# A change to a kernel

A Trainium2 kernel in raw Bass. Each change is traced through the code before it is run; then its result is given, and at the end why.

## The inputs

From the reference program:

~~~python
D_MODEL = 1024
BATCH = 1
SEQ = 512
DEPTH = 2
HEAD_DIM = 64
ATTN_HQ = 8
ATTN_HKV = 2
ATTN_GROUP = ATTN_HQ // ATTN_HKV
WINDOW = 128
ATTN_BLOCK = 128
ROT_DIM = HEAD_DIM // 4
ROPE_THETA = 500000.0
DN_H = 4
DN_DK = 64
DN_DV = 64
DN_CONV = 4
DN_CHUNK = 64
CV_GROUPS = 4
CV_C = CV_GROUPS * HEAD_DIM
CV_K = 31
ATTN_QW = ATTN_HQ * HEAD_DIM
ATTN_KVW = ATTN_HKV * HEAD_DIM
DN_KW = DN_H * DN_DK
DN_VW = DN_H * DN_DV
D_MIX = ATTN_QW + DN_VW + CV_C
IN_SIZES = (ATTN_QW, ATTN_KVW, ATTN_KVW, DN_KW, DN_KW, DN_VW, DN_H, DN_H, DN_VW, 2 * CV_C)
N_IN = ATTN_QW + 2 * ATTN_KVW + 2 * DN_KW + 2 * DN_VW + 2 * DN_H + 2 * CV_C
D_FF = 2816
N_EXPERTS = 8
TOP_K = 2
D_FF_EXPERT = 1024
N_DENSE = (DEPTH + 1) // 2
N_MOE = DEPTH // 2
EPS = 1e-6
kernel_name = 'hymba_style_swa_deltanet_conformer_moe_adaln'
~~~

The reference program's inputs, by name, type and shape:

~~~text
x: float32 [1, 512, 1024]
c: float32 [1, 1024]
positions: int32 [1, 512]
ada_w: float32 [2, 2, 1024, 3072]
ada_b: float32 [2, 2, 3072]
norm_mix_g: float32 [2, 1024]
norm_ffn_g: float32 [2, 1024]
w_in: float32 [2, 1024, 2312]
attn_sinks: float32 [2, 8]
dn_conv_w: float32 [2, 4, 768]
dn_a_log: float32 [2, 4]
dn_dt_bias: float32 [2, 4]
dn_norm_g: float32 [2, 64]
cv_dw_w: float32 [2, 31, 256]
cv_dw_b: float32 [2, 256]
cv_ln_g: float32 [2, 256]
cv_ln_b: float32 [2, 256]
w_out: float32 [2, 1024, 1024]
ffn_w_gate: float32 [1, 1024, 2816]
ffn_w_up: float32 [1, 1024, 2816]
ffn_w_down: float32 [1, 2816, 1024]
router_w: float32 [1, 1024, 8]
router_b: float32 [1, 8]
moe_w_gate: float32 [1, 8, 1024, 1024]
moe_w_up: float32 [1, 8, 1024, 1024]
moe_w_down: float32 [1, 8, 1024, 1024]
final_norm_g: float32 [1024]
~~~

## The kernel

This version passes the check below. Parts that the changes do not touch are left out, as marked.

~~~python
import numpy as np
import concourse.bass as bass
from concourse import mybir
from contextlib import ExitStack
F32 = mybir.dt.float32
F32R = mybir.dt.float32r
I32 = mybir.dt.int32
ALU = mybir.AluOpType
ACT = mybir.ActivationFunctionType
AX = mybir.AxisListType
P = 128
D = 1024
S = 512
# ... lines 14 to 21 left out
CV_K = 31
# ... lines 23 to 42 left out
for _n, _w in (("adab", 96), ("ng", 4 * DC), ("fg", DC), ("c", DC), ("wba", DEPTH * DC * 8), ("dtb", DEPTH),
               ("alog", DEPTH), ("sink", DEPTH * 8), ("dconv", DEPTH * 6 * 4), ("dng", DEPTH),
               ("cconv", DEPTH * 2 * CV_K), ("cb", DEPTH * 2), ("lng", DEPTH * 2), ("lnb", DEPTH * 2),
# ... lines 46 to 68 left out
G_IN, G_GATE, G_FFN, G_END = 8, 12, 20, 48
# ... lines 70 to 72 left out
LANDED_BEFORE = 2 * [2 + (G_FFN - G_IN) // 2] + 2 * [2] + 2 * [G_END - G_FFN] + (RING - 6) * [0]
def slot_of(head):
    return head % 2 * 2 + head // 2
def constants():
# ... lines 77 to 113 left out
    for hp in range(2):
        for par in range(2):
            h = hp * 2 + par
            selg[4 + h, hp, par * 64:par * 64 + 64] = 1.0
            heads[par * 64:par * 64 + 64, hp, 4 + h] = 1.0
            heads[par * 64:par * 64 + 64, 2 + hp, h] = 1.0
# ... lines 120 to 145 left out
def trunk(nc, xT, consts, params, pos, ada, w8, w11, wm, outT):
    ctx = ExitStack()
    with ctx:
        def sb(name, shape, dt=F32, stack=ctx):
            return stack.enter_context(nc.sbuf_tensor(name, [P] + shape, dt))
        sems = {}
        def sem(name):
            if name not in sems:
                sems[name] = ctx.enter_context(nc.semaphore(name))
            return sems[name]
# ... lines 156 to 167 left out
        cosb = sb("cosb", [S])
        sinb = sb("sinb", [S])
# ... lines 170 to 176 left out
        with ExitStack() as room:
            sb("below", [6 * KD * P + 13 * 1024], stack=room)
            posi = sb("posi", [S], I32, stack=room)
            ang = sb("ang", [5, S], stack=room)
# ... lines 181 to 226 left out
        def adar(g):
            at = 5 + 2 * (g % 4) if g < G_IN else 13 + 2 * (g % 2)
            return scr[:, at * 1024:(at + 2) * 1024]
        def ada_landed(engine, g):
            if g < G_IN:
                engine.wait_ge(sem(f"landed{g % 4}"), 16 * (g // 4) + 16)
            else:
                engine.wait_ge(sem(f"landed{g % 2}"), 16 * (2 + (g - G_IN) // 2) + 16)
# ... lines 235 to 238 left out
        ps = ctx.enter_context(nc.psum_tensor("ps", [P, 8, 512], F32))
# ... lines 240 to 253 left out
        def four_banks():
            return ps[:, 2:6, :].rearrange("p b (v j) -> p (b v) j", j=128)
        def byhead(ap):
            return ap.rearrange("p (h m j) -> p h m j", h=4, m=4)
        def side(ap, n):
            return ap[:, n * S:(n + 1) * S]
# ... lines 260 to 262 left out
        TT, TC, EL, EA, XX, MT, QG, NP = (unit(n) for n in (3, 4, 5, 6, 6, 11, 12, 2))
        KGAT, VBKBG, UW = pairs(unit(7, 2)), pairs(unit(9, 2)), pairs(unit(0, 2))
        ST = unit(11)[:, 0:7 * 128].rearrange("p (n a j) -> p n a j", n=7, a=2)
        EX = [side(unit(3 + a // 2), a % 2).rearrange("p (c k) -> p c k", c=2) for a in range(4)]
        PT = [side(unit(9 + a // 2), a % 2).rearrange("p (c k q) -> p c k q", c=2, k=2) for a in range(4)]
        OSQ, ORMS, YD = unit(5), unit(6), unit(12)
        ZERO = unit(18)
        QT = [side(unit(19 + c // 2), c % 2) for c in range(4)]
        KT, VT = side(unit(21), 0), side(unit(21), 1)
        ON = side(unit(21), 1)
        UT, CY, ZT = unit(22), unit(23), unit(24)
        ROTT = side(unit(25), 0)
        VTOK = side(unit(25), 1).rearrange("p (n d) -> p n d", n=4)
        R8, LN8, G8, Z8, T8, X8 = (side(unit(n), a)[0:8] for n, a in ((24, 0), (24, 1), (25, 0), (25, 1), (23, 0), (22, 0)))
# ... lines 277 to 285 left out
        def tile_of(kind):
            if kind < K0:
                return QT[kind]
            return {K0: KT, V0: VT, CB: side(CY, 0), CB + 1: side(CY, 1), DZ: side(ZT, 0), DZ + 1: side(ZT, 1)}[kind]
        def conv_in(i):
            return VV[:, i - 4, :] if i >= 4 else QK[:, i // 2, i % 2, :]
        def by_pe(g):
            return g < G_IN and g % 2 == 1
        def summed(g):
            return g // 2 + 1 if g < G_IN else g + 1 - G_IN // 2
        LO_OF = [[6 * layer + at for at in (1, 3, 5, 6)] for layer in range(DEPTH)]
        block = ctx.enter_context(nc.Block())
        @block.sync
        def _(sp):
            def load_ada(g):
                if g == G_IN:
                    sp.wait_ge(sem("sincos"), 2)
                before = g - 4 if g < G_IN else g - 2
                if 0 <= before < G_IN and g < G_IN:
                    if by_pe(before):
                        sp.wait_ge(sem("ada_used"), before + 1)
                    else:
                        sp.wait_ge(sem("ada_acc"), summed(before))
                elif before >= G_IN:
                    sp.wait_ge(sem("ada_acc"), summed(before))
                ring = g % 4 if g < G_IN else g % 2
                sp.dma_start(adar(g), ada[g, :, :]).then_inc(sem(f"landed{ring}"), 16)
            def load_ada_half(g, half):
                if g == G_FFN:
                    sp.wait_ge(sem("ylo_ready"), 6)
                elif half == 0:
                    sp.wait_ge(sem("ada_hstep"), 7 * (g - 1 - G_FFN) + 4)
                else:
                    sp.wait_ge(sem("ada_acc"), summed(g - 1))
                sp.dma_start(adah[:, half, :], ada[g, :, half * 1024:half * 1024 + 1024])\
                    .then_inc(sem(f"landed{4 + half}"), 16)
            def load_tile(g):
                if g >= 2:
                    sp.wait_ge(sem("lo_ready"), g - 1)
                wide = T_DN0 <= g < T_DN0 + 16
                at = g if g < T_DN0 else g - 16
                for first in (T_IN[0], T_IN[1] - 16):
                    if first <= at < first + N_IN_TILES:
                        at = first + ORDER[at - first]
                        break
                src = w11[g - T_DN0, :, :] if wide else w8[at, :, :]
                width = KD * P if wide else DC * P
                sp.dma_start(raw[:, g % 2, 0:width], src).then_inc(sem(f"tile_in{g % 2}"), 16)
            sp.dma_start(par[:], params).then_inc(sem("par_in"), 16)
            sp.dma_start(posi[:], pos.partition_broadcast(P)).then_inc(sem("pos_in"), 16)
            load_ada(0)
            load_ada(1)
            sp.dma_start(cst[:], consts).then_inc(sem("cst_in"), 16)
            load_ada(2)
            load_ada(3)
            sp.dma_start(x[:], xT.rearrange("(c p) s -> p c s", p=P)).then_inc(sem("x_in"), 16)
            load_tile(0)
            load_tile(1)
            for g in range(4, G_IN):
                load_ada(g)
            for t in range(N_IN_TILES):
                load_tile(t + 2)
                if t == 0:
# ... lines 349 to 359 stand in the diff
            for i in range(FC):
                for j in range(2):
                    load_tile(T_GU0 + 2 * i + j + 2)
                    load_ada_half(G_FFN + i, j)
            for n in range(DC):
                for j in range(2):
                    load_tile(T_DN0 + 2 * n + j + 2)
                    if G_FFN + FC + n < G_END:
                        load_ada_half(G_FFN + FC + n, j)
            for g in range(T_IN[1] + 2, T_MOE + 2):
                load_tile(g)
            def load_moe(g, at):
                if g >= RING:
                    low_done(sp, g - RING)
                sp.dma_start(rawm_tile(g), wm[bass.ds(at, 1), :, g % 2 * 2 * S:(g % 2 + 1) * 2 * S]
                             .rearrange("a p n -> p (a n)")).then_inc(sem(f"landed{g % RING}"), 16)
            def load_slots(b):
                if b >= 2:
                    sp.wait_ge(sem("xt_done"), b - 1)
                sp.dma_start(xg[:, b % 2, :], xs[b * P:(b + 1) * P, :]).then_inc(sem(f"xg_in{b % 2}"), 16)
            def store_slots(b):
                sp.wait_ge(sem("y_ready"), b + 1)
                sp.dma_start(ys[b * P:(b + 1) * P, :], yb[:, b % 2, :]).then_inc(sem(f"y_out{b % 2}"), 16)
            sp.wait_ge(sem("ylo_ready"), 6 * DEPTH)
            for b in range(NB):
                if b < NE:
                    expert = b
                else:
                    if b == NE:
                        sp.wait_ge(sem("eb_ready"), 1)
                    expert = sp.value_load(ebi[0:1, b - NE:b - NE + 1], min_val=0, max_val=NE - 1)
                for t in range(NT):
                    if b == 0 and t == RING:
                        sp.wait_ge(sem("xs_done"), 8 * 16)
                        load_slots(0)
                        load_slots(1)
                    if b and t == 16 and b + 1 < NB:
                        load_slots(b + 1)
                    if b and t == 20:
                        store_slots(b - 1)
                    at = expert * NUN + t // 2
                    if not isinstance(at, int):
                        at = sp.snap(at, min_val=0, max_val=NE * NUN - 1)
                    load_moe(b * NT + t, at)
            store_slots(NB - 1)
            for c in range(4):
                sp.wait_ge(sem("out_ready"), c + 1)
                sp.dma_start(outT.rearrange("(n p) s -> p n s", p=P)[:, :, c * P:(c + 1) * P], x[:, :, c * P:(c + 1) * P])\
                    .then_inc(sem("stored"), 16)
            sp.wait_ge(sem("stored"), 4 * 16)
        @block.gpsimd
        def _(pool):
            for name in ("bank_free0", "bank_free1", "glo_ready"):
                pool.sem_inc(sem(name), 1)
            pool.memset(ZERO, 0.0).then_inc(sem("zeroed"), 1)
            two_pi = 2 * np.pi
            c1 = 6.28125
            c2 = float(np.float32(np.round((two_pi - c1) * 2 ** 17) / 2 ** 17))
# ... lines 418 to 426 left out
            turn(pool.tensor_copy(ang[:, 0, :], posi[:]))
            pool.wait_ge(sem("cst_in"), 16)
            turn(pool.tensor_scalar(ang[:, 0, :], ang[:, 0, :], C("invf"), None, ALU.mult))
            for n, shift in ((2, 0.0), (3, 0.25)):
                turn(pool.tensor_scalar(ang[:, 1, :], ang[:, 0, :], float(1 / two_pi), shift, ALU.mult, ALU.add))
                turn(pool.tensor_scalar(ang[:, 1, :], ang[:, 1, :], magic, None, ALU.add))
                turn(pool.tensor_scalar(ang[:, 1, :], ang[:, 1, :], magic, None, ALU.subtract))
                prev = ang[:, 0, :]
                for cc in (c1, c2, c3, c4):
                    turn(pool.tensor_scalar(ang[:, 4, :], ang[:, 1, :], -cc, None, ALU.mult))
                    turn(pool.tensor_tensor(ang[:, n, :], ang[:, 4, :], prev, ALU.add))
                    prev = ang[:, n, :]
                turn(pool.tensor_scalar(ang[:, n, :], ang[:, n, :], float(two_pi * shift), float(np.float32(3.1415925)),
                                        ALU.add, ALU.min))
                pool.tensor_scalar(ang[:, n, :], ang[:, n, :], -float(np.float32(3.1415925)), None, ALU.max)\
                    .then_inc(sem("ang_ready"), 1)
# ... lines 443 to 458 left out
        def _(pe):
# ... lines 460 to 496 left out
            for layer in range(DEPTH):
# ... lines 498 to 529 left out
                def columns():
# ... lines 531 to 536 left out
                    for hp in range(2):
                        ins = pe.matmul(ps[:, 7, 192 + 8 * hp:200 + 8 * hp], C("selg", 8)[:, hp * P:(hp + 1) * P],
# ... lines 539 to 552 left out
                def query_scale(hp):
                    pe.wait_ge(sem("ex8_ready"), v)
                    if hp:
                        pe.wait_ge(sem("qg_ready"), 2 * layer + 1)
                    pe.matmul(ps[:, 6, :], C("selg", 8)[:, hp * P:(hp + 1) * P], X8, start=True, stop=True)\
# ... lines 558 to 563 left out
                def feature_units():
                    for hp in range(2):
                        for m in range(4):
                            for cp in range(2):
                                for par in range(2):
                                    yield 2 * hp + par, 2 * m + cp, (2 * par + hp) * 4 + m, slice(64 * cp, 64 * cp + 64), \
# ... lines 570 to 609 left out
                def solve():
# ... lines 611 to 615 left out
                    ins.then_inc(sem("uw_done"), 1)
                def absorb():
                    pe.wait_ge(sem("uw_low"), v)
                    pe.wait_ge(sem("uw_high"), v)
                    for hd, m, cp, u, cr, pr in units():
                        at = hd // 2 * 8 + 4 * cp + m
                        ins = pe.matmul(ps[64 * (hd % 2):64 * (hd % 2) + 64, 2 + at // 4, at % 4 * 128:at % 4 * 128 + 128],
                                        UW[cr, u, 64:128], KGAT[cr, u, :], start=True, stop=True)
                    ins.then_inc(sem("wk_done"), 1)
                def scan_step(n):
                    cr = slice(64 * (n % 2), 64 * (n % 2) + 64)
                    if n == 0:
                        pe.wait_ge(sem("np_ready"), v)
                        pe.wait_ge(sem("r_ready"), v)
                    else:
                        pe.wait_ge(sem("state_ready"), 7 * layer + n)
                    for k in range(2 if n else 1):
                        if k:
                            pe.wait_ge(sem("scan_begun"), 6 * layer + n)
                        for hp in range(2):
                            for par in range(2):
                                u = (2 * par + hp) * 4 + n // 2
                                pr = slice(64 * par, 64 * par + 64)
                                o = ps[pr, 5 + 2 * hp, 256 + n % 2 * 64:320 + n % 2 * 64]
                                if k == 0:
                                    ins = pe.matmul(o, KGAT[cr, u, 0:64], UW[cr, u, 0:64], start=True, stop=(n == 0))
                                else:
                                    ins = pe.matmul(o, cmp(NP)[pr, hp * 8 + n % 2 * 4 + n // 2, :], ST[pr, n - 1, hp, :],
                                                    start=False, stop=True)
                        ins.then_inc(sem("scan_begun" if n and k == 0 else "scan_done"), 1)
                def outputs():
                    pe.wait_ge(sem("state_ready"), 7 * v)
                    def of_state(hp, par, n):
                        pr = slice(64 * par, 64 * par + 64)
                        return pe.matmul(ps[pr, 6 + hp, n * 64:n * 64 + 64], ST[pr, n - 1, hp, :], cmp(QG)[pr, hp * 8 + n, :],
                                         start=True, stop=False)
                    def of_chunk(hp, par, n):
                        u, pr = (2 * par + hp) * 4 + n // 2, slice(64 * par, 64 * par + 64)
                        cr = slice(64 * (n % 2), 64 * (n % 2) + 64)
                        return pe.matmul(ps[pr, 6 + hp, n * 64:n * 64 + 64], UW[cr, u, 0:64], KGAT[cr, u, 64:128],
                                         start=(n == 0), stop=True)
                    for m in range(NCH // 2):
                        for hp in range(2):
                            for n, par in ((2 * m, 1), (2 * m + 1, 0)):
                                if n:
                                    ins = of_state(hp, par, n)
                            ins.then_inc(sem("o_states"), 1)
                            if m or hp:
                                pe.wait_ge(sem("o_chunks"), 8 * layer + 2 * m + hp)
                            for n, par in ((2 * m, 0), (2 * m + 1, 1)):
                                if n:
                                    of_state(1 - hp, par, n)
                                of_chunk(1 - hp, par, n)
                            pe.wait_ge(sem("o_states"), 8 * layer + 2 * m + hp + 1)
                            of_chunk(hp, 1, 2 * m)
                            of_chunk(hp, 0, 2 * m + 1).then_inc(sem("o_chunks"), 1)
                def output_sums():
                    pe.wait_ge(sem("o_read"), v)
                    for hp in range(2):
                        ins = pe.matmul(ps[:, 6 + hp, :], C("bones"), side(OSQ, hp), start=True, stop=True)
# ... lines 676 to 761 left out
                def conv_sum(src, waited, done):
                    pe.wait_ge(sem(waited), v)
                    for n in range(2):
                        ins = pe.matmul(ps[:, 6, :], C("ones"), side(src, n), start=(n == 0), stop=(n == 1))
# ... lines 766 to 788 left out
                if layer == 0:
                    pe.wait_ge(sem("crms_ready"), 1)
                    for g in range(G_IN, G_GATE):
# ... lines 792 to 925 left out
        def _(act):
# ... lines 927 to 964 left out
            for layer in range(DEPTH):
# ... lines 966 to 985 left out
                    act.wait_ge(sem("cols_done"), v)
                    cols = ps[:, 7, 128:192].rearrange("p (m k h) -> p m k h", m=4, k=4)
                    mark(act.activation(colb, cols[:, :, 3, :], ACT.Copy), "act_step")
                    act.activation(cole, cols[:, :, 0:3, :], ACT.Exp)
                    act.activation(egl, ps[:, 7, 192:208], ACT.Exp).then_inc(sem("cole_ready"), 1)
                def decays(kind, out):
                    act.wait_ge(sem("spread_done"), 2 * layer + kind + 1)
                    for u in range(NU):
                        ins = act.activation(cmp(out)[:, u, :], two(2 + 2 * kind)[:, u, :], ACT.Exp,
                                             bias=colb[:, u % 4, u // 4:u // 4 + 1])
                    ins.then_inc(sem("et_ready"), 1)
                def queries_by_keys():
                    act.wait_ge(sem("gram_read"), 2 * layer + 1)
                    act.activation(KGAT[:, :, 64:128], four_banks()[:, :, 64:128], ACT.Copy).then_inc(sem("gram_read"), 1)
                def values_scaled(par):
                    act.wait_ge(sem("vtok_done"), 2 * layer + par + 1)
                    for u in range(8 * par, 8 * par + 8):
                        ins = act.activation(VBKBG[:, u, 0:64], ps[:, 6, u % 8 * 64:u % 8 * 64 + 64], ACT.Copy,
                                             scale=cole[:, u % 4, 2, u // 4:u // 4 + 1])
                    ins.then_inc(sem("vb_ready"), 1)
                def x_out(lv):
                    act.wait_ge(sem("x_done"), 5 * layer + lv)
                    if lv == 1:
                        act.wait_ge(sem("at_ready"), v)
                    else:
                        act.wait_ge(sem("yt_done"), 5 * layer + lv - 1)
                    act.activation(cmp(XX), two(2), ACT.Copy).then_inc(sem("xs_ready"), 1)
                def solved():
                    act.wait_ge(sem("uw_done"), v)
                    act.activation(UW[:, 0:8, :], four_banks()[:, 0:8, :], ACT.Copy).then_inc(sem("uw_low"), 1)
                def absorbed():
                    act.wait_ge(sem("wk_done"), v)
                    act.activation(cmp(NP), four_banks()[:, :, 0:64], ACT.Copy, scale=-1.0).then_inc(sem("np_ready"), 1)
                def copied(t):
                    act.activation(tile_of(ORDER[t]), ps[:, t % 2, :], ACT.Silu if t >= I_DZ else ACT.Copy)\
                        .then_inc(free(t), 1)
                    if I_V <= t < I_DZ:
                        act.wait_ge(free(t), U_IN[layer] + t // 2 + 1)
                        act.sem_inc(sem("tile_copied"), 1)
                for t in range(N_IN_TILES):
                    if I_INV <= t < I_INV + 5:
                        if t == 9:
                            values_scaled(0)
                        x_out(t - I_INV + 1)
                        if t == 9:
                            values_scaled(1)
                    if 1 <= t < 5:
                        conv_silu(t - 1)
                    if t == 5:
                        rows_logged()
                    if t == 6:
                        rows_of()
                        columns_of()
                        decays(0, EL)
                    if t == 14:
                        solved()
                    if t == 15:
                        absorbed()
# ... lines 1044 to 1049 stand in the diff
                        act.wait_ge(sem("tile_done"), T_IN[layer] + t + 1)
                        copied(t)
                    if t == 6:
                        decays(1, EA)
                    if t == 7:
                        act.wait_ge(sem("dconv_done"), 6 * v)
                        mark(act.activation(unit(2), unit(2), ACT.Silu), "act_step")
                        act.sem_inc(sem("vsilu_ready"), 1)
# ... lines 1058 to 1067 stand in the diff
                    act.wait_ge(sem("mx_ready"), STEPS * layer + i + 1)
                    for c in range(2):
                        ins = act.activation(EX[i % 4][:, c, lo:256], EX[i % 4][:, c, lo:256], ACT.Exp,
                                             bias=negm[p][:, at + c:at + c + 1], accum_out=rsum[p][:, at + c:at + c + 1])
                    if i % 4 == 3:
                        ins = act.activation(esk[p], esk[p], ACT.Exp)
                    ins.then_inc(sem("exp_ready"), 1)
                def turned(i):
                    lo = 1 if i < 4 else 0
                    act.wait_ge(sem("pt_done"), STEPS * layer + i + 1)
                    if i >= 4:
                        act.wait_ge(sem("pv_done"), STEPS * layer + i - 3)
                    act.activation(PT[i % 4][:, :, lo:2, :],
                                   ps[:, 2 + i % 2, :].rearrange("p (c k q) -> p c k q", c=2, k=2)[:, :, lo:2, :],
                                   ACT.Copy).then_inc(sem("pt_ready"), 1)
                def attended(n):
                    act.wait_ge(sem("ot_done"), 4 * layer + n + 1)
                    act.activation(hhi[:, 0:4, n * P:(n + 1) * P], ps[:, 5, :].rearrange("p (c q) -> p c q", c=4), ACT.Copy)\
                        .then_inc(sem("yhi_ready"), 1)
                exps(0)
                for i in range(STEPS):
                    if i + 1 < STEPS:
                        exps(i + 1)
                    turned(i)
                    if i == 2:
                        act.wait_ge(sem("cxc_ready"), v)
                        act.activation(UT, CY, ACT.Square).then_inc(sem("csq_ready"), 1)
                    if i == 4:
                        act.wait_ge(sem("cvar_done"), v)
                        mark(act.activation(rstd[:], ps[:, 6, :], ACT.Ln, scale=1.0 / 256, bias=C("eps")), "act_step")
                        act.activation(rstd[:], rstd[:], ACT.Exp, scale=-0.5).then_inc(sem("crms_ready"), 1)
                    if i in (6, 10, 14):
                        attended(i // 4 - 1)
                    if i == 7:
                        act.wait_ge(sem("cn_ready"), v)
                        for n in range(2):
                            ins = act.activation(side(CY, n), side(CY, n), ACT.Silu,
                                                 scale=PR("lng", layer * 2 + n), bias=PR("lnb", layer * 2 + n))
                        mark(ins, "act_step")
                        act.activation(hhi[:, 6:8, :], CY.rearrange("p (a s) -> p a s", a=2), ACT.Copy)\
                            .then_inc(sem("yhi_ready"), 1)
                    if i == 8:
                        act.wait_ge(sem("o_chunks"), 8 * v)
                        act.activation(OSQ, ps[:, 6:8, :].rearrange("p b n -> p (b n)"), ACT.Square)\
                            .then_inc(sem("osq_ready"), 1)
                    if i == 10:
                        act.wait_ge(sem("oss_done"), v)
                        mark(act.activation(ORMS, ps[:, 6:8, :].rearrange("p b n -> p (b n)"), ACT.Ln, scale=1.0 / 64,
                                            bias=C("eps")), "act_step")
                        act.activation(ORMS, ORMS, ACT.Exp, scale=-0.5).then_inc(sem("orms_ready"), 1)
                    if i == 12:
                        act.wait_ge(sem("yd_ready"), v)
                        act.activation(hhi[:, 4:6, :], YD.rearrange("p (a s) -> p a s", a=2), ACT.Copy)\
                            .then_inc(sem("yhi_ready"), 1)
                attended(3)
                s = 2 * layer + 1
                for n in range(DC):
                    if n:
# ... lines 1126 to 1244 left out
        def _(dve):
# ... lines 1246 to 1255 left out
            def tt(out, a, b, op=ALU.mult):
                return dve.tensor_tensor(out, a, b, op)
            def stt(out, a, s, b, op0=ALU.mult, op1=ALU.add):
                return dve.scalar_tensor_tensor(out=out, in0=a, scalar=s, in1=b, op0=op0, op1=op1)
            def split(g):
# ... lines 1261 to 1263 left out
                dve.tensor_tensor(wlo[:, slot, 0:width], raw[:, slot, 0:width], whi[:, slot, 0:width].bitcast(F32),
                                  ALU.subtract).then_inc(sem("lo_ready"), 1)
# ... lines 1266 to 1268 left out
            def low_part(s, k):
                dve.wait_ge(sem("hhi_ready"), 8 * s + k + 1)
                stt(hlo[:, k, :], h[:, k, :], mod[:, s * 24 + k:s * 24 + k + 1], hhi[:, k, :].bitcast(F32), ALU.add,
                    ALU.subtract).then_inc(sem("h_ready"), 1)
# ... lines 1273 to 1290 left out
            def ada_groups(gs):
                for g in gs:
                    ada_landed(dve, g)
                for k in range(DC):
                    for g in gs:
                        j = g % 4
                        w = adar(g)[:, k * 256:(k + 1) * 256]
                        if k == 0:
                            ins = ada_first(g, w)
                        else:
                            dve.wait_ge(sem("ada_step"), 7 * (summed(g) - 1) + k)
                            ins = stt(adac[:, j, :], w, cact[:, k:k + 1], adac[:, j, :])
                        ins.then_inc(sem("ada_acc") if k == DC - 1 else sem("ada_step"), 1)
# ... lines 1304 to 1317 left out
            for g in (0, 2, 4, 6):
                ada_groups((g,))
# ... lines 1320 to 1322 left out
            dve.wait_ge(sem("ada_used"), G_IN)
            modulation(0, 2 * G_IN, 0, 1)
            for layer in range(DEPTH):
# ... lines 1326 to 1344 left out
                def short_conv(t):
                    dve.wait_ge(sem("tile_done"), T_IN[layer] + t + 1)
                    o, src = conv_in(t), ps[:, t % 2, :]
                    if t == 0 and layer == 0:
                        dve.wait_ge(sem("ada_used"), G_IN)
# ... lines 1350 to 1359 left out
                def query_scaled(hp):
                    dve.wait_ge(sem("qg_done"), 2 * layer + hp + 1)
                    dve.wait_ge(sem("dn_sq_ready"), 4 * v)
                    tt(side(QG, hp), ps[:, 6, :], QK[:, 1, hp, :]).then_inc(sem("qg_ready"), 1)
                def lev(n):
                    return C("lev")[:, n * 64:(n + 1) * 64].unsqueeze(1).broadcast_to([P, NU, 64])
                def decayed():
                    dve.wait_ge(sem("gram_done"), v)
                    tt(cmp(EL), four_banks()[:, :, 0:64], cmp(EL)).then_inc(sem("gram_read"), 1)
                    dve.wait_ge(sem("gram_read"), 2 * layer + 1)
                    link(tt(cmp(TT), cmp(EL), lev(0)))
                    link(tt(cmp(TT), C("istk").unsqueeze(1).broadcast_to([P, NU, 64]), cmp(TT), ALU.subtract))
                    mark(dve.transpose(TC, TT), "t_ready")
                    mark(tt(cmp(MT), cmp(EL), lev(1)), "mt_ready")
                    dve.wait_ge(sem("gram_read"), 2 * v)
                    tt(KGAT[:, :, 64:128], KGAT[:, :, 64:128], cmp(EA)).then_inc(sem("at_ready"), 1)
                def keys_scaled():
                    dve.wait_ge(sem("ktok_done"), v)
                    dve.wait_ge(sem("cole_ready"), v)
                    keys = ps[:, 4:6, :].rearrange("p b (h m j) -> p (b h) m j", h=2, m=4)
                    tt(VBKBG.rearrange("p (h m) j -> p h m j", h=4)[:, :, :, 64:128], keys, scale_of(0))
                    tt(KGAT.rearrange("p (h m) j -> p h m j", h=4)[:, :, :, 0:64], keys, scale_of(1))\
                        .then_inc(sem("kg_ready"), 1)
                def level(lv):
                    if lv < 5:
                        dve.wait_ge(sem("x_done"), 5 * layer + lv)
                        mark(tt(cmp(MT), cmp(EL), lev(lv + 1)), "mt_ready")
                    if lv > 1:
                        taps(3)
                    dve.wait_ge(sem("yt_done"), 5 * layer + lv)
                    if lv < 5:
                        link(tt(cmp(TT), cmp(TT), two(4), ALU.subtract))
                        mark(dve.transpose(TC, TT), "t_ready")
                    else:
                        mark(tt(cmp(TT), cmp(TT), two(4), ALU.subtract), "tt_final")
                def gated_conv(t):
                    dve.wait_ge(sem("csig_ready"), v)
                    dve.wait_ge(sem("tile_done"), T_IN[layer] + t + 1)
                    dve.wait_ge(sem("qg_ready"), 2 * v)
                    link(tt(side(UT, t - I_CA), ps[:, t % 2, :], side(CY, t - I_CA)))
                    dve.sem_inc(sem(f"bank_free{t % 2}"), 1)
                def roped(c):
                    q = KT if c == 4 else QT[c]
                    at = 5 * layer + (1 if c == 4 else c + 2)
                    dve.wait_ge(sem("rot_done"), at)
                    link(tt(ROTT, ps[:, 6, :], sinb[:]))
                    link(tt(q, q, cosb[:]))
                    mark(tt(q, q, ROTT, ALU.add), "roped")
                tap_list = [(d, n) for d in range(CV_K) for n in range(2)]
                def taps(m):
                    for _ in range(min(m, len(tap_list))):
                        d, n = tap_list.pop(0)
                        o, src = side(CY, n), side(UT, n)
                        w = PR("cconv", (layer * 2 + n) * CV_K + CV_K - 1 - d)
                        if d == 0:
                            ins = dve.tensor_scalar(o, src, w, PR("cb", layer * 2 + n), ALU.mult, ALU.add)
                        else:
                            dve.wait_ge(sem(f"tap{n}"), CV_K * layer + d)
                            ins = stt(o[:, d:], src[:, :S - d], w, o[:, d:])
                        ins.then_inc(sem(f"tap{n}"), 1)
                def state(n):
                    dve.wait_ge(sem("scan_done"), 7 * layer + n + 1)
                    new = ps[:, 5:8:2, 256 + n % 2 * 64:320 + n % 2 * 64]
                    if n == 0:
                        mark(dve.tensor_copy(ST[:, 0], new), "state_ready")
                    else:
# ... lines 1426 to 1445 stand in the diff
                        short_conv(t)
                    if t == 12:
                        dve.wait_ge(sem("vt_done"), v)
# ... lines 1449 to 1461 stand in the diff
                        gated_conv(t)
                    if t == 10 and layer == 0:
                        dve.wait_ge(sem("sincos"), 2)
                        link(dve.tensor_scalar(cosb[:], cosb[:], C("rotm"), C("nrotm"), ALU.mult, ALU.add))
                        link(dve.tensor_scalar(sinb[:], sinb[:], C("rotm"), None, ALU.mult))
                    if 12 <= t < 17:
# ... lines 1468 to 1477 stand in the diff
                    ex = EX[i % 4][:, :, lo:256]
                    dve.wait_ge(sem("scores_done"), STEPS * layer + i + 1)
                    if i >= 4:
                        dve.wait_ge(sem("pt_done"), STEPS * layer + i - 3)
                    link(stt(ex, ps[:, b, :].rearrange("p (c k) -> p c k", c=2)[:, :, lo:256], HD ** -0.5,
                             C("amask")[:, lo:256].unsqueeze(1).broadcast_to([P, 2, 256 - lo])))
                    link(dve.tensor_reduce(mx[p][:, at:at + 2], ex, AX.X, ALU.max))
                    ins = stt(negm[p][:, at:at + 2], mx[p][:, at:at + 2], -1.0, nsink[:, at:at + 2], ALU.mult, ALU.min)
                    if i % 4 == 3:
                        link(ins)
                        ins = tt(esk[p], negm[p], nsink, ALU.subtract)
                    mark(ins, "mx_ready")
                def normed(n):
                    p = n % 2
                    dve.wait_ge(sem("pv_done"), STEPS * layer + 4 * n + 4)
                    dve.wait_ge(sem("exp_ready"), STEPS * layer + 4 * n + 4)
                    link(tt(rden[p], rsum[p], esk[p], ALU.add))
                    link(dve.reciprocal(rden[p], rden[p]))
                    if n:
                        dve.wait_ge(sem("ot_done"), 4 * layer + n)
                    tt(ON.rearrange("p (c a d) -> p a c d", c=4, a=2),
                       ps[:, 4, :].rearrange("p (c a d) -> p a c d", c=4, a=2),
                       rden[p].rearrange("p (a c) -> p a c", a=2).unsqueeze(3).broadcast_to([P, 2, 4, 64]))\
                        .then_inc(sem("on_ready"), 1)
                def attended(n):
                    dve.wait_ge(sem("yhi_ready"), LO_OF[layer][n])
                    tt(hlo[:, 0:4, n * P:(n + 1) * P], ps[:, 5, :].rearrange("p (c q) -> p c q", c=4),
                       hhi[:, 0:4, n * P:(n + 1) * P].bitcast(F32), ALU.subtract).then_inc(sem("ylo_ready"), 1)
                cy = CY.rearrange("p (a s) -> p a s", a=2)
                link(dve.tensor_scalar(nsink, PR("sink", layer * 8, 8), -1.0, None, ALU.mult))
# ... lines 1508 to 1514 stand in the diff
                        dve.sem_inc(sem("taps_done"), 1)
                    if i in (2, 4, 6):
                        state(3 + i // 2)
                    if i == 3:
                        dve.wait_ge(sem("cmean_done"), v)
                        mark(stt(cy, ps[:, 6:7, :].broadcast_to([P, 2, S]), -1.0 / 256, cy), "cxc_ready")
                    if i in (6, 10, 14):
                        normed(i // 4 - 1)
                    if i == 7:
                        dve.wait_ge(sem("crms_ready"), v)
                        dve.wait_ge(sem("csq_ready"), v)
                        tt(cy, cy, rstd[:].unsqueeze(1).broadcast_to([P, 2, S])).then_inc(sem("cn_ready"), 1)
                    if i in (8, 12):
                        attended(i // 4 - 2)
                    if i == 9:
                        dve.wait_ge(sem("yhi_ready"), 6 * layer + 2)
                        tt(hlo[:, 6:8, :], cy, hhi[:, 6:8, :].bitcast(F32), ALU.subtract).then_inc(sem("ylo_ready"), 1)
                        dve.wait_ge(sem("o_chunks"), 8 * v)
                        for j in range(2):
                            dve.wait_ge(sem(f"bank_free{j}"), U_IN[layer] + 9)
                        dve.wait_ge(sem("osq_ready"), v)
                        mark(stt(YD, ps[:, 6:8, :].rearrange("p b n -> p (b n)"), PR("dng", layer), ZT, ALU.mult, ALU.mult),
                             "o_read")
                    if i == 13:
                        dve.wait_ge(sem("orms_ready"), v)
                        tt(YD, YD, ORMS).then_inc(sem("yd_ready"), 1)
                    if i == 15:
                        dve.wait_ge(sem("yhi_ready"), 6 * layer + 4)
                        tt(hlo[:, 4:6, :], YD.rearrange("p (a s) -> p a s", a=2), hhi[:, 4:6, :].bitcast(F32), ALU.subtract)\
                            .then_inc(sem("ylo_ready"), 1)
                attended(2)
                normed(3)
                attended(3)
                def residual(n, j, done, gate, uses):
                    dve.wait_ge(sem("tile_done"), done)
                    dve.wait_ge(sem(f"bank_free{j}"), uses)
                    stt(x[:, bass.ds(n, 1), :], ps[:, j:j + 1, :], mod[:, bass.ds(n + gate, 1)], x[:, bass.ds(n, 1), :])\
                        .then_inc(sem(f"bank_free{j}"), 1)
                if layer == 0:
                    dve.wait_ge(sem("ada_used"), G_GATE)
                    modulation(2 * G_IN, 2 * G_GATE)
                s = 2 * layer + 1
                for n in range(DC):
                    split(T_OUT[layer] + n + 2)
                    if layer == 0:
                        ada_groups((G_GATE + n,))
                    residual(n, n % 2, T_OUT[layer] + n + 1, layer * 48 + 16, U_OUT[layer] + n // 2)
                if layer == 0:
                    dve.wait_ge(sem("ada_used"), G_FFN)
                    modulation(2 * G_GATE, 2 * G_FFN, 1, 2)
                inverse(s)
                scaled(s)
                if layer == 0:
                    dve.wait_ge(sem("xs_cleared"), 16 * NB)
                    for i in range(FC):
                        for j in range(2):
                            split(T_GU0 + 2 * i + j + 2)
                            ada_half(G_FFN + i, j)
# ... lines 1573 to 1577 left out
                        tt(glo[:, i, :], gt[:], ghi[:, i, :].bitcast(F32), ALU.subtract).then_inc(sem("glo_ready"), 1)
# ... lines 1579 to 1590 left out
                else:
# ... lines 1592 to 1609 left out
                    mark(tt(four(2), four(1), four(0), ALU.subtract), "route_in")
# ... lines 1611 to 1628 left out
                    link(tt(base, incl, over, ALU.subtract))
# ... lines 1630 to 1650 left out
                    def low(q):
# ... lines 1652 to 1656 left out
                        tt(lo_pair(q), raw_pair(q), hi_pair(q).bitcast(F32), ALU.subtract).then_inc(sem("lom_dve"), 1)
                    def tokens(b):
                        dve.wait_ge(sem("xgh_ready"), b + 1)
                        tt(xgl[:], ps[:, 0:2, :].rearrange("p b (k s) -> p (b k) s", s=P), xgh[:].bitcast(F32),
                           ALU.subtract).then_inc(sem("xgl_ready"), 1)
# ... lines 1662 to 1667 left out
                    def hidden(b, half):
                        dve.wait_ge(sem("hih_ready"), 2 * b + half + 1)
                        tt(hil[:, 4 * half:4 * half + 4, :], ps[:, 4 + half, :].rearrange("p (k s) -> p k s", s=P),
                           hih[:, 4 * half:4 * half + 4, :].bitcast(F32), ALU.subtract).then_inc(sem("hil_ready"), 1)
# ... lines 1672 to 1707 left out
def kernel(**inputs):
# ... lines 1709 to 1716 left out
    for layer in range(DEPTH):
# ... lines 1718 to 1745 left out
    put("cconv", a["cv_dw_w"].reshape(DEPTH, CV_K, 2, P).transpose(3, 0, 2, 1))
# ... lines 1747 to 1762 left out
~~~

## The check

Each version is built for the chip and then run in the instruction-level simulator with its race detector on. The run must end, and the outputs must be finite and agree with the reference within bounds. A version can fail by a data race, a semaphore race, a deadlock, NaN or inf, wrong values, a read of memory that it has not written, or a refusal by the build. The simulator fills memory that was never written with NaN and refuses most reads of bytes that still belong to an earlier tile. The race detector takes semaphore waits and drains, with what follows from them, as order. Queue order serves between TensorE's matmuls and transposes, except in the row-tile case below; on another engine it does not order a compute instruction's write after an earlier compute instruction's read, whatever the distance. It also counts as data races, when nothing orders them, two engines on one PSUM bank and 32-partition quadrant, reads included; two matmuls from different row tiles of one tiling mode into one bank and quadrant; and two Pool instructions in which different Q7 cores both read or both write the same 16 partitions, the cores being counted from each operand's start partition. A wait on an engine's compute instruction covers its earlier compute instructions. Most reads of SBUF or PSUM bytes last written under another tensor's name are refused, padding included.

## Change 1, to the kernel above

~~~diff
--- before.py
+++ after.py
@@ -349,11 +349,12 @@
                     sp.wait_ge(sem("zeroed"), 1)
                 if t < NB:
                     sp.dma_start(xs[t * P:(t + 1) * P, :], ZERO).then_inc(sem("xs_cleared"), 16)
-                if t == 9:
+                if t == 2:
                     load_ada(G_IN)
                     load_ada(G_IN + 1)
-                if t in (14, 15):
-                    load_ada(G_IN + t - 12)
+                if t == 6:
+                    load_ada(G_IN + 2)
+                    load_ada(G_IN + 3)
             for n in range(DC):
                 load_tile(N_IN_TILES + n + 2)
                 load_ada(G_GATE + n)
@@ -1044,6 +1045,10 @@
                     split(T_IN[layer] + t + 2)
                     if t == 0:
                         soft_plus()
+                        if layer == 0:
+                            act.wait_ge(sem("ang_ready"), 2)
+                            act.activation(sinb[:], ang[:, 2, :], ACT.Sin).then_inc(sem("sincos"), 1)
+                            act.activation(cosb[:], ang[:, 3, :], ACT.Sin).then_inc(sem("sincos"), 1)
                     if t == 7:
                         queries_by_keys()
                     if t >= I_CB and not I_CA <= t < I_V:
@@ -1058,10 +1063,6 @@
                         for j in range(2):
                             act.wait_ge(free(j), U_IN[layer] + 4)
                         act.activation(CY, CY, ACT.Sigmoid).then_inc(sem("csig_ready"), 1)
-                        if layer == 0:
-                            act.wait_ge(sem("ang_ready"), 2)
-                            act.activation(sinb[:], ang[:, 2, :], ACT.Sin).then_inc(sem("sincos"), 1)
-                            act.activation(cosb[:], ang[:, 3, :], ACT.Sin).then_inc(sem("sincos"), 1)
                 def exps(i):
                     p, at = i // 4 % 2, i // 2 % 2 * 4 + i % 2 * 2
                     lo = P if i < 4 else 0
@@ -1426,20 +1427,20 @@
                         for hp in range(2):
                             ins = stt(ST[:, n, hp, :], ST[:, n - 1, hp, :], egl[:, hp * 8 + n:hp * 8 + n + 1], new[:, hp, :])
                         mark(ins, "state_ready")
+                def solved():
+                    dve.wait_ge(sem("uw_done"), v)
+                    dve.tensor_copy(UW[:, 8:16, :], four_banks()[:, 8:16, :]).then_inc(sem("uw_high"), 1)
+                def queries_less_absorbed():
+                    dve.wait_ge(sem("wk_done"), v)
+                    for hp in range(2):
+                        q = side(QG, hp).rearrange("p (m c j) -> p c m j", m=4, c=2)
+                        ins = tt(q, q, ps[:, 2 + 2 * hp:4 + 2 * hp, :]
+                                 .rearrange("p c (m j) -> p c m j", j=P)[:, :, :, 64:128], ALU.subtract)
+                    ins.then_inc(sem("r_ready"), 1)
                 for t in range(N_IN_TILES):
                     if t == 7:
                         query_scaled(0)
                         query_scaled(1)
-                    if t == 15:
-                        dve.wait_ge(sem("uw_done"), v)
-                        dve.tensor_copy(UW[:, 8:16, :], four_banks()[:, 8:16, :]).then_inc(sem("uw_high"), 1)
-                    if t == 16:
-                        dve.wait_ge(sem("wk_done"), v)
-                        for hp in range(2):
-                            q = side(QG, hp).rearrange("p (m c j) -> p c m j", m=4, c=2)
-                            ins = tt(q, q, ps[:, 2 + 2 * hp:4 + 2 * hp, :]
-                                     .rearrange("p c (m j) -> p c m j", j=P)[:, :, :, 64:128], ALU.subtract)
-                        ins.then_inc(sem("r_ready"), 1)
                     if t >= 16:
                         state(2 * (t - 16))
                     if t < 6:
@@ -1449,13 +1450,13 @@
                         dve.tensor_copy(VTOK, ps[:, 6, :].rearrange("p (n d) -> p n d", n=4)).then_inc(sem("vtok_ready"), 1)
                     if I_INV <= t < I_INV + 5:
                         level(t - I_INV + 1)
+                    if t == 6:
+                        keys_scaled()
                     split(T_IN[layer] + t + 2)
                     if t == 0:
                         rows_begin()
                     if t == 1:
                         rows_end()
-                    if t == 6:
-                        keys_scaled()
                     if t == 7:
                         decayed()
                     if I_CA <= t < I_V:
@@ -1468,10 +1469,21 @@
                         roped((4, 0, 1, 2, 3)[t - 12])
                     if t >= 16:
                         state(2 * (t - 16) + 1)
-                    if layer == 0 and 12 <= t < 16:
-                        ada_groups((G_IN + t - 12,))
+                    if layer == 0 and t == 5:
+                        ada_groups((G_IN,))
+                        ada_groups((G_IN + 1,))
+                    if layer == 0 and t in (6, 9):
+                        ada_groups((G_IN + (2 if t == 6 else 3),))
                     if t >= 10:
-                        taps(4 if t < 14 else 6)
+                        taps(3 if t == 13 else 4 if t != 15 else 6)
+                    if t == 13:
+                        solved()
+                        taps(1)
+                    if t == 14:
+                        queries_less_absorbed()
+                        taps(2)
+                    if t == 17:
+                        taps(2)
                 def maxima(i):
                     n, p, b, at = i // 4, i // 4 % 2, i % 2, i // 2 % 2 * 4 + i % 2 * 2
                     lo = P if n == 0 else 0
@@ -1508,7 +1520,7 @@
                 for i in range(STEPS):
                     maxima(i)
                     if i < 2:
-                        taps(5 if i == 0 else 2 * CV_K)
+                        taps(6 if i == 0 else 2 * CV_K)
                     if i == 1:
                         for n in range(2):
                             dve.wait_ge(sem(f"tap{n}"), CV_K * v)
~~~

### Trace

1. Hunks in order.
   - SP: `load_ada(8)`, `load_ada(9)` move from t=9 to t=2. `load_ada(10)`, `load_ada(11)` move from t=14, 15 to t=6. They touch scr units 13..16 and `landed0/1`, with waits on `sincos` and `ada_acc`.
   - ACT, two hunks: the two Sin activations move to t=0 of layer 0. They read `ang`, write `sinb`/`cosb` and increment `sincos`.
   - DVE: the inline blocks at t=15 and t=16 become `solved()` and `queries_less_absorbed()`. They touch PSUM banks 2..5, `UW`, `QG`, `uw_high` and `r_ready`.
   - DVE: `keys_scaled()` moves ahead of `split` at t=6 (banks 4, 5).
   - DVE: `ada_groups` moves to t=5 (8 and 9), t=6 (10) and t=9 (11). `solved()` runs at the end of t=13 and `queries_less_absorbed()` at the end of t=14. Tap counts change.
   - DVE attention loop: `taps(5…)` becomes `taps(6…)`.

2. Memory of the early `load_ada`. `below` takes `6 * KD * P + 13 * 1024`, so `posi` and `ang` (512 + 2560 words) appear to lie on units 13..15, the ring `13 + 2 * (g % 2)`. Could the DMA overwrite `ang` while it is in use? `if g == G_IN: sp.wait_ge(sem("sincos"), 2)` comes first. Both Sin reads precede that count, and they waited for `ang_ready` 2, which covers Pool's earlier work. This closes.

3. Shared semaphore. `landed0` gets 16 each from g=0, 4, 8 and 10. Could g=8 fill the count that g=4 is waited on? SP at t=2 first does `load_tile(4)`, which waits `lo_ready` 3, that is DVE's `split(2)`. In DVE's order that split follows `dve.wait_ge(sem("ada_used"), G_IN)`, so g=0..7 have been consumed. g=10 waits `ada_acc` >= `summed(8)` = 5, so g=8 has landed and been used. g=11 waits 6, for g=9. No mixing.

4. Deadlock through the ada moves. DVE's t=5 sums 8 and 9, loaded at SP t=2. SP at t=6 issues `load_tile(8)` (needs `lo_ready` 7, DVE t=4), then waits `ada_acc` 5 and 6 from DVE's t=5. DVE's t=6 `split(8)` needs tile 8, which SP issued before those waits. Group 10 at t=6 then needs `landed0` 64, which comes. `ada_step` for g=8 starts at 7*4+1, and groups still run in order 8, 9, 10, 11. `adac` slots 0..3 are distinct, and the sum on PE still comes after `crms_ready`. No cycle.

5. Sin at ACT t=0: its wait is met by Pool, whose printed chain needs only input DMAs. DVE still reads `cosb` behind `sincos` 2 at t=10. Fine.

6. `keys_scaled()` before `split(8)`. Could PE's key transposes need tile 8 first? `cole_ready` comes from ACT at t=6 ahead of ACT's `split(8)`, so that part cannot need tile 8. The PE lines that raise `ktok_done` are left out; no cycle shows in print.

7. `solved()` at DVE t=13: could PE's solve need something DVE does later? `values_scaled` at t=9 sits under `I_INV <= t`, so I_INV is at most 9 and level 5 comes by t=13, before `solved()`. ACT's own `solved()` stands at the head of t=14, ahead of its `split(16)` and `copied(14)`, so PE cannot need those before solving. DVE's `split(15)` and `roped(0)` precede the new wait. No cycle.

8. Banks during the two solved copies. ACT reads `four_banks()[:, 0:8, :]`; with `(b v)` and v=4 per bank, that is banks 2 and 3. DVE reads `8:16`, banks 4 and 5. Both may start at `uw_done` in parallel without sharing a bank.

9. Now the pair after `wk_done`. ACT at t=15: `act.wait_ge(sem("wk_done"), v)` then `act.activation(cmp(NP), four_banks()[:, :, 0:64], …)`, which reads all 16 units, banks 2..5, columns 0..63 of each 128. DVE: `dve.wait_ge(sem("wk_done"), v)` then reads `ps[:, 2 + 2 * hp:4 + 2 * hp, :]` at columns 64..127: hp=0 banks 2, 3; hp=1 banks 4, 5. Columns differ but banks and all four quadrants are the same. The Trainium skill's page on PSUM says two engines on one bank and quadrant collide even when both read disjoint columns.

10. What ordered the two before the change? DVE ran its block at the head of t=16, after its `split(17)` of t=15. That split subtracts `whi`, the high part of tile 17, which ACT's `split(17)` at t=15 evidently supplies, after `absorbed()` at the head of that ACT trip. So DVE's read came after ACT's by the high-part hand-off (the exact wait in `split` is left out, but the subtract must follow its operand).

11. What orders them now? DVE's block ends t=14, after `split(16)`. ACT's `split(16)` belongs to ACT t=14, before `absorbed()`. DVE's `roped(1)` and taps at t=14 depend on tile 13 and on earlier taps, not on `np_ready`. DVE therefore has no path behind ACT's `absorbed()`.

12. Is there the reverse order, ACT after DVE's read? ACT's steps between `solved()` and `absorbed()` are `split(16)` and `copied(14)`, waiting on tile 14 among the printed lines. PE's `absorb` waits `uw_low` and `uw_high`, both earlier than the reads. `r_ready` is consumed by PE's `scan_step(0)`, which also waits `np_ready`, so the printed lines make both reads its predecessors and order neither against the other. Both engines are released by the same `wk_done` increment.

13. Remaining taps, layer total 62.
    - The levels give 4*3 = 12.
    - t=10..12 give 12, t=13 gives 3+1, t=14 gives 4+2, t=15 gives 6, t=16 gives 4, t=17 gives 4+2.
    - That is 50; the attention loop's 6 and then `2 * CV_K` finish the rest, bounded by `min(m, len(tap_list))`.
    - `taps_done` still follows the waits on both tap semaphores.

14. Weighing: the loads, Sin move and solved copies hold. The reads of banks 2..5 by ACT's `absorbed()` and DVE's `queries_less_absorbed()` have lost the hand-off that separated them. That is met in layer 0 on every schedule as an unordered pair, since the detector judges order and not chance timing. The forecast is a PSUM bank conflict reported as a data race; a stall in the left-out PE lines around `ktok_done` is the lesser possibility.

Verdict before the run: it fails with a data race (chance of passing: 7 in 100).

### Result

The version failed with a data race.

~~~text
PsumBankConflict: PSUM bank conflict (core 0): DVE READ(ps) and the earlier Activation READ(ps) both use PSUM bank 2, partitions 0-31, and nothing orders them: the earlier instruction is Activation instruction #119 and engine DVE is only synchronized with Activation instructions through #117.
Prior Instruction I-10847 : ACT Activation wait:S[wk_done]>=1 out=[dt.float32@scr_set+2048:[[26624, 128], [1, 1024]]] in=[dt.float32@ps_set+1024:[[4096, 128], [128, 16], [1, 64]], 0, -1, 0] func=ActivationFunctionType.Copy  update:S[np_ready]++1
Current Instruction I-13193 : DVE TensorTensor wait:S[wk_done]>=1 out=[dt.float32@scr_set+12288:[[26624, 128], [64, 2], [128, 4], [1, 64]]] in=[dt.float32@scr_set+12288:[[26624, 128], [64, 2], [128, 4], [1, 64]], dt.float32@ps_set+1088:[[4096, 128], [128, 8], [1, 64]]] op=AluOpType.subtract 
~~~

## Trying a fix

Steps 9 to 12 found this: the message's prior read is `absorbed()`, updating `np_ready` from `ps_set+1024`; the current one is `queries_less_absorbed()`, reading `ps_set+1088`, in bank 2, partitions 0-31. DVE is synchronized with Activation only through #117, and must cover #119; waiting for `np_ready` supplies that.

~~~diff
--- before.py
+++ after.py
@@ -1433,4 +1433,5 @@
                 def queries_less_absorbed():
                     dve.wait_ge(sem("wk_done"), v)
+                    dve.wait_ge(sem("np_ready"), v)
                     for hp in range(2):
                         q = side(QG, hp).rearrange("p (m c j) -> p c m j", m=4, c=2)
~~~

`np_ready` rises once per layer, on the activation that reads banks 2..5, so both DVE subtractions now follow it in both layers. The new risk is a cycle: DVE at the end of t=14 waits for ACT at t=15, which first needs `copied(14)`. DVE has already passed `split(14)` and `split(16)`, so tile 14 should not need later DVE work. Left-out PE waits, or another hidden fault of the moves, remain the smaller risk. Chance of passing: 84 in 100.

The patched version passed the check.

The run confirms that the one added wait removes the reported conflict and brings no deadlock in the simulator; the patched version was not run on a chip. It cures the fault. DVE gives up starting its subtraction before ACT's copy ends; all hunks of the change stay. Making ACT wait for `r_ready` before its copy would be another place, not tried. The forecast's view that tile 14 needs no later DVE work rested partly on left-out PE lines.

## Why change 1 failed

The deciding rule is the check's: two engines on one PSUM bank and 32-partition quadrant need an order, reads included. Before the change, DVE's place after the `split` of t=15 likely protected the pair, through a left-out wait on ACT's high part. A chip could be harmed too: the Trainium skill's PSUM page measures overlapping ScalarE and VectorE reads of one bank and quadrant raising `PSUM_COLLISION`, mostly with wrong data (this kernel: not run).

The trace in hindsight. Steps 9, 11 and 12 decided it and hold: the same banks, and no order either way between the two readers.

Step 10 rests on the left-out wait in `split`, and step 6 on left-out PE lines. The patched version keeps the early loads, the Sin move and the earlier `keys_scaled()`, and it passed, which settles the doubts of steps 2 to 8 for the check.

To carry over. When a PSUM access is moved on one engine, check what still orders it against every access of another engine to the same bank and quadrant, reads included; a shared producer semaphore does not order two readers, even on disjoint columns.
